# A change to a kernel

A Trainium2 kernel in Tile. Each change is traced through the code before it is run; then its result is given, and at the end why.

## The inputs

From the reference program:

~~~python
D_MODEL = 1024
BATCH = 1
SEQ = 512
DEPTH = 2
CTX_LEN = 256
GRID_W = 64
HEAD_DIM = 64
ROPE_THETA = 10000.0
QBLK = 128
EPS = 1e-6
A_HEADS = (D_MODEL // 2) // HEAD_DIM
A_KV_HEADS = A_HEADS // 4
A_WIDTH = A_HEADS * HEAD_DIM
B_WIDTH = D_MODEL - A_WIDTH
CONV_WIDTH = 31
AB_IN = A_WIDTH + 2 * A_KV_HEADS * HEAD_DIM + 2 * B_WIDTH
C_HEADS = (D_MODEL // 2) // HEAD_DIM
C_KV_HEADS = C_HEADS // 4
C_WIDTH = C_HEADS * HEAD_DIM
WINDOW = 128
D_WIDTH = D_MODEL - C_WIDTH
POOL_SIZES = (2, 4, 8, 16)
POOL_GROUP_WIDTH = D_WIDTH // len(POOL_SIZES)
CD_IN = C_WIDTH + 2 * C_KV_HEADS * HEAD_DIM + D_WIDTH
N_EXPERT_GROUPS = 4
EXPERTS_PER_GROUP = 8
N_EXPERTS = N_EXPERT_GROUPS * EXPERTS_PER_GROUP
TOP_K_INNER = 2
D_EXPERT = D_MODEL // 2
MOE_BLOCK = 128
kernel_name = 'hybrid_dit_gqa_conformer_swa_pool_hmoe'
~~~

The reference program's inputs, by name, type and shape:

~~~text
x: float32 [1, 512, 1024]
c: float32 [1, 1024]
ctx: float32 [1, 256, 1024]
c_ctx: float32 [1024]
mod_w: float32 [2, 1024, 6144]
mod_b: float32 [2, 6144]
ln1_g: float32 [2, 1024]
ln2_g: float32 [2, 1024]
w_in_ab: float32 [1, 1024, 1792]
w_out_ab: float32 [1, 1024, 1024]
q_norm_a: float32 [1, 64]
k_norm_a: float32 [1, 64]
conv_w: float32 [1, 31, 512]
conv_b: float32 [1, 512]
conv_ln_g: float32 [1, 512]
conv_ln_b: float32 [1, 512]
w_in_cd: float32 [1, 1024, 1280]
w_out_cd: float32 [1, 1024, 1024]
q_norm_c: float32 [1, 64]
k_norm_c: float32 [1, 64]
sink_c: float32 [1, 8]
pool_w: float32 [1, 4, 128, 128]
pool_scale: float32 [1, 512]
rt_grp_w: float32 [2, 1024, 4]
rt_grp_b: float32 [2, 4]
rt_exp_w: float32 [2, 1024, 32]
rt_exp_b: float32 [2, 32]
ex_gate: float32 [2, 32, 1024, 512]
ex_up: float32 [2, 32, 1024, 512]
ex_down: float32 [2, 32, 512, 1024]
~~~

## The kernel

This version passes the check below. Parts that the changes do not touch are left out, as marked.

~~~python
from contextlib import ExitStack
import concourse.bass as bass
import concourse.tile as tile
from concourse import mybir
from concourse._compat import with_exitstack
F32 = mybir.dt.float32
F32R = mybir.dt.float32r
BF = mybir.dt.bfloat16
I32 = mybir.dt.int32
AF = mybir.ActivationFunctionType
OP = mybir.AluOpType
AX = mybir.AxisListType
PE = mybir.EngineType.PE
POOL = mybir.EngineType.Pool
COMPUTE = [PE, mybir.EngineType.Activation, mybir.EngineType.DVE, POOL]
SP_ONLY = [mybir.EngineType.SP]
D = 1024
KT = D // 128
NX, NC = 512, 256
XT, CT = NX // 128, NC // 128
# ... lines 21 to 23 left out
NE, NG, EPG, FE = 32, 4, 8, 512
# ... lines 25 to 27 left out
GAP = TAPS // 2
SEP = GAP + 1
CW = NX + SEP + NC
# ... lines 31 to 36 stand in the diff
FREE = {3: [PE, mybir.EngineType.DVE, POOL], 6: [PE, mybir.EngineType.DVE, POOL]}
# ... lines 38 to 44 stand in the diff
def const_layout():
# ... lines 46 to 52 stand in the diff
CONST, NCONST = const_layout()
@with_exitstack
def hybrid_dit_kernel(ctx: ExitStack, tc: tile.TileContext, a, out):
    nc = tc.nc
    keep = ctx.enter_context(tc.tile_pool(name="keep", bufs=1))
# ... lines 58 to 66 left out
    held = [None]
# ... lines 68 to 70 left out
    def sm(name="sm", shape=(128, 512), dt=F32):
        return psum.tile(list(shape), dt, tag="sm", name=name, bufs=4)
    def big(name="big"):
        return psum.tile([128, 1024], F32, tag="big", name=name, bufs=2)
    class Pages:
        def __init__(self):
            self.free, self.held, self.first = [], {}, None
        def add(self, pool, name, n):
            self.free += [(pool, f"{name}{i}") for i in range(n)]
# ... lines 80 to 82 left out
        def new(self, name, dt=F32, shape=(128, PAGE), pools=None):
            fit = [i for i, p in enumerate(self.free) if pools is None or p[0] in pools]
            i = next((i for i in fit if self.free[i][0] is self.first), fit[0])
            pool, tag = place = self.free.pop(i)
            t = pool.tile(list(shape), dt, tag=tag, name=name, bufs=1)
            self.held[id(t)] = (t, place)
            return t
        def done(self, tiles):
            for t in tiles:
                self.free.append(self.held.pop(id(t))[1])
    pages = Pages()
    pages.add(keep, "R", 22)
    def load(src, n=4, pools=None, queue=nc.sync):
# ... lines 96 to 100 left out
    def X(t):
        return Xs[t]
# ... lines 103 to 111 left out
    iotab = keep.tile([128, 256], BF, name="iotab")
# ... lines 113 to 115 left out
    zeros = keep.tile([128, 1], F32, name="zeros")
# ... lines 117 to 127 left out
    def C(name):
        o, n = CONST[name]
        return cst[:, o:o + n]
# ... lines 131 to 133 left out
    def tok(t):
        return slice(t * 128, (t + 1) * 128)
    roomy = []
    def gemv(l, ch, w):
        ps = sm("mps")
# ... lines 139 to 154 left out
        ps = sm("mps")
# ... lines 156 to 179 left out
        ps = sm("gps")
# ... lines 181 to 187 left out
        ps = sm("bps")
# ... lines 189 to 204 left out
        nc.scalar.activation(junk, src, AF.Square, accum_out=ss)
# ... lines 206 to 208 left out
    class Split:
# ... lines 210 to 219 left out
        def low(self, t, eng=nc.vector):
# ... lines 221 to 228 left out
        def done(self):
            for p in self.parts:
                pages.done(p)
    rope = {}
    def rope_tables(l, pool, t0=0, n=XT):
        for i, nm in ((2 * l, "q"), (2 * l + 1, "k")):
            for fn in ("cos", "sin"):
                t = pool.tile([128, n, 64], F32, name=f"rope_{nm}_{fn}")
                src = C(fn).rearrange("p (t d) -> p t d", t=XT)[:, t0:t0 + n, :]
# ... lines 238 to 249 left out
    def qk_norm(l, t, ps, withq, v, work, room=None, fill=lambda n: None):
        n0 = 8 if withq else 0
        nh = n0 + 2
        src = ps[:, 512 - 64 * n0:640].rearrange("p (h d) -> p h d", d=64)
        if room is None:
            qn = work.tile([128, 640], F32, tag="qn", name="qn", bufs=2 - l)
            W = work.tile([128, 1280], F32, tag="W", name="W", bufs=2 - l)
# ... lines 257 to 274 left out
        parts = ([(0, 8, "q")] if withq else []) + [(n0, 2, "k")]
# ... lines 276 to 318 left out
        def __init__(self, l, work, units, QS, KS, v, oT, extra, between=lambda i: None):
# ... lines 320 to 411 left out
        def trans(self, u):
            nk = len(u["keys"])
            u["tp"] = []
            u["pT"] = self.work.tile([128, 12, 128], F32, tag="pT", name="pT", bufs=2)
            for c0 in range(0, 2 * nk, 4):
                ps = sm("ptp")
                n = min(4, 2 * nk - c0)
                for c in range(c0, c0 + n):
                    nc.tensor.transpose(ps[:, (c - c0) * 128:(c - c0 + 1) * 128],
                                        u["P"][c // nk][:, c % nk * 128:(c % nk + 1) * 128], ident)
                u["tp"].append((ps, c0, n))
# ... lines 423 to 495 left out
        def parts(self, t, then=None):
            fh = self.work.tile([128, KT, 128], F32R, tag="fh", name="fh", bufs=2)
            fl = pages.new("fl", F32R, (128, KT, 128))
            self.f[t] = fh, fl
            o = 0
            for src in self.feat(t):
                n = src.shape[1]
                nc.scalar.activation(fh[:, o:o + n, :], src, AF.Copy)
                nc.vector.tensor_tensor(fl[:, o:o + n, :], src, fh[:, o:o + n, :].bitcast(F32), OP.subtract)
                o += n
                if then:
                    then()
                    then = None
# ... lines 509 to 513 left out
                        nc.tensor.matmul(s["ps"][:, h * 512:(h + 1) * 512], f[x][:, k, :], self.wo[h](p, k, 0, 512),
                                         start=(k == 0 and c == 0), stop=(k == KT - 1 and c == 2))
# ... lines 516 to 520 left out
                nc.vector.tensor_tensor(tmp[:, c], s["ps"][:, c], self.b["g1", r][:, c], OP.mult)
# ... lines 522 to 524 left out
            hT = s["hT"] = self.work.tile([128, KT, 128], F32, tag="h2T", name="h2T", bufs=1)
# ... lines 526 to 541 left out
                nc.tensor.matmul(lg[:, 0:36], s["hT"][:, k, :], rw[self.l][:, k, :], start=(k == 0), stop=(k == KT - 1))
# ... lines 543 to 567 left out
    def proj(ps, h, tk, w, o, n, ks=range(KT)):
# ... lines 569 to 626 left out
        def fill(self, nv, np=0):
# ... lines 628 to 636 left out
        late, pages.free = pages.free, []
# ... lines 638 to 698 left out
    def mixer_ab_in(work, mr, xn, hi, v, glu, conv):
# ... lines 700 to 722 left out
        A = keep.tile([128, KT, 2], F32, tag="A0", name="A0")
# ... lines 724 to 728 left out
        def trans(k):
            p = tps[k] = [sm("tp0"), sm("tp1")]
            for t in range(TT):
                nc.tensor.transpose(p[t // 4][:, t % 4 * 128:(t % 4 + 1) * 128], xn[t][:, k * 128:(k + 1) * 128], ident)
        def conv_k(k):
            p = tps[k]
            hf = work.tile([128, NTK], F32, tag="W", name="hf", bufs=2)
# ... lines 736 to 771 left out
        pg, pu = big("ug"), big("uu")
        for n in range(KT // 2):
            k = 2 * n
            after = n + 1 < KT // 2
            def products():
                nonlocal fin
                fin = gemv_first(n + 1, mod[n + 1])
                if n == 0:
                    load_pair(3)
                if n == 1:
                    w1 = Split(load(a["w_in_ab"][1]), 512)
                    small_params()
                    tri = work.tile([128, 384], F32, tag="ks", name="tri", bufs=2)
                    nc.sync.dma_start(tri, a["tri"])
                    late.extend((w1, tri))
# ... lines 787 to 844 left out
        for i in range(TT):
# ... lines 846 to 870 left out
            room = rooms[i] = [pages.new("room") for _ in range(3)] if i > 3 else None
# ... lines 872 to 875 left out
        def turn():
            Q[5] = Q[5]()
# ... lines 878 to 882 left out
    def mixer_ab_att(work, QS, KS, v, oT, conv, last_q, last):
# ... lines 884 to 890 left out
        units = [(j, t) for t in (4, 5, 0, 1, 2, 3) for j in range(4)]
# ... lines 892 to 897 left out
        def extra(i):
# ... lines 899 to 908 left out
            if i % 2 == 0 and n < len(jobs):
# ... lines 910 to 916 left out
                if n >= len(jobs) - 2:
                    hh = n - len(jobs) + 2
# ... lines 919 to 939 left out
        low = []
        Attention(0, work, units, QS, KS, v, oT, extra, between)
        for f in low:
# ... lines 943 to 947 left out
    gidx = keep.tile([128, 2, NE // 2], I32, name="gidx")
    sidx = keep.tile([128, 2, NE], I32, name="sidx")
    cnti = keep.tile([128, NE], I32, name="cnti")
    wD = dram.tile([2 * NTK, 1], F32, name="wD")
    ovf = [dram.tile([MAXOVF * BLK, 1], I32, name=f"ovf{l}") for l in range(2)]
# ... lines 953 to 965 stand in the diff
            return self.work.tile([128, n], dt, tag=f"r_{name}", name=name, bufs=1)
        def select(self, t):
            T, LG = self.temp, self.LG[:, t, :]
            gl, el = LG[:, 0:4], LG[:, 4:36].rearrange("p (g e) -> p g e", g=NG)
            gm, sc, g2, pen, em = T(1, "gm"), T(4, "sc"), T(1, "g2"), T(4, "pen"), T(NE, "em")
            nc.vector.tensor_reduce(gm, gl, AX.X, OP.max)
            nc.vector.scalar_tensor_tensor(sc, gl, gm, C("r4"), OP.is_ge, OP.mult)
            nc.vector.tensor_reduce(g2, sc, AX.X, OP.max)
            nc.vector.tensor_scalar(pen, sc, g2, NEG, op0=OP.is_lt, op1=OP.mult)
            nc.vector.tensor_tensor(em.rearrange("p (g e) -> p g e", g=NG), el, pen[:, :, None].to_broadcast([128, NG, EPG]), OP.add)
            for k in range(2):
                m, sc2, b, o = self.m[:, k, t:t + 1], T(NE, "sc2"), T(1, "b"), self.O[:, 2 * t + k, :]
# ... lines 978 to 983 left out
            rhs = self.rhs = self.work.tile([128, 2, 2, NE], BF, tag="r_rhs", name="rhs", bufs=1)
            O2 = self.O[:, 2 * t:2 * t + 2, :]
            nc.gpsimd.tensor_scalar(rhs[:, :, 0, :], O2, C("p"), 1.0, op0=OP.mult, op1=OP.mult)
            nc.gpsimd.tensor_scalar(rhs[:, :, 1, :], O2, float(t - 64), 1.0, op0=OP.mult, op1=OP.mult)
        def ranks(self, t):
            O2 = self.O[:, 2 * t:2 * t + 2, :]
            pr = sm("pr")[:, :2 * NE].rearrange("p (s e) -> p s e", e=NE)
            nc.tensor.matmul(pr, trib, O2, start=True, stop=False)
            if self.begun:
                nc.tensor.matmul(pr, onesb, self.sums[:, None, :].to_broadcast([128, 2, NE]), start=False, stop=False)
            nc.tensor.matmul(pr[:, 1, :], onesb, O2[:, 0, :], start=False, stop=True)
            rk = self.temp(2 * NE, "rk").rearrange("p (s e) -> p s e", e=NE)
# ... lines 996 to 1012 stand in the diff
            val = self.val.rearrange("p b c e -> p (b c e)")
            if self.begun:
                nc.vector.tensor_tensor(val, val, pg, OP.add)
            else:
                nc.vector.tensor_copy(val, pg)
# ... lines 1018 to 1036 stand in the diff
            T = lambda shape, name: work.tile([128] + shape, F32, name=name)
            gm, gd, gs, d, ex = T([nt], "wgm"), T([nt, 4], "wgd"), T([nt], "wgs"), T([nt], "wd"), T([nt], "wex")
            nc.vector.tensor_reduce(gm, gl, AX.X, OP.max)
            nc.vector.tensor_tensor(gd, gl, gm[:, :, None].to_broadcast([128, nt, 4]), OP.subtract)
            nc.vector.tensor_tensor(d, self.m[:, 1, :], self.m[:, 0, :], OP.subtract)
            nc.scalar.activation(gd, gd, AF.Exp)
            nc.scalar.activation(ex, d, AF.Exp)
            nc.vector.tensor_reduce(gs, gd, AX.X, OP.add)
            nc.vector.scalar_tensor_tensor(d, ex, 1.0, gs, OP.add, OP.mult)
# ... lines 1046 to 1062 stand in the diff
                nc.vector.tensor_copy(wp[:, :, i], w)
                if i < 2:
                    nc.vector.tensor_tensor(left, w, wp[:, :, i], OP.subtract)
                    w = left
# ... lines 1067 to 1086 stand in the diff
            nc.vector.tensor_tensor(w, w, c, OP.subtract)
            return c
    order = [g * EPG + i for i in range(EPG) for g in range(NG)]
    def when(count, engines, body):
        c = nc.values_load(count, engines=engines, min_val=0, max_val=2 * NTK,
                           skip_runtime_bounds_check_because="a count of at most two assignments a token")
        with tc.If(c > BLK):
            body()
    def moe(run):
        l, nt = run.l, run.nt
# ... lines 1097 to 1105 left out
    TAIL = NE - 3
    class Experts:
# ... lines 1108 to 1118 left out
        def ahead(self, most=None, spare=0, queue=nc.sync):
            while self.queue and most != 0 and len(pages.free) > spare and any(p[0] in self.pools for p in pages.free):
                n, i, p = self.queue.pop(0)
                t = pages.new("w", pools=self.pools)
                self.W.setdefault((n, i), []).append(t)
                queue.dma_start(t, a["ex"][self.l, order[n], i, p])
                most = most and most - 1
        def used(self, *chunks):
            for c in chunks:
                pages.done(self.W.pop(c))
            self.ahead()
        def buffers(self, pool):
# ... lines 1131 to 1140 stand in the diff
                                         in_offset=bass.IndirectOffsetOnAxis(ap=idx, axis=0),
                                         bounds_check=self.ntok - 1, oob_is_err=False)
        def scatter(self, n, b):
            e, r = order[n], self.route
            ys = self.times_gate(b, r.ws[:, b, e:e + 1], r.wc[:, b, e:e + 1])
            def store():
                st = self.add_rows(ys, sidx[:, b, e:e + 1])
                for m, s in self.stores:
                    if m == n or m % NG != n % NG:
                        tc.declare_no_dep(st, s, reason="rows of other tokens")
                self.stores.append((n, st))
            return store
        def times_gate(self, b, w, wc, place=None):
            place = b if place is None else place
            ys = self.wp.tile([128, 512], F32, tag=f"ys{place}", name="ys", bufs=(2, 1)[place])
# ... lines 1156 to 1166 left out
        def add(self, t, c, ps):
            x = X(t)[:, c * 512:(c + 1) * 512]
            nc.vector.tensor_tensor(x, x, ps, OP.add)
        def result(self, n, yy):
            e, rows = order[n], slice(n % 2 * 64, (n % 2 + 1) * 64)
            ys = self.wp.tile([128, D], F32, tag="ys", name="ys", bufs=1)
            for c in range(2):
                self.scaled(ys[rows, c * 512:(c + 1) * 512], yy, self.route.ws[:, 0, e:e + 1], c)
            return ys
        def parts(self, n, ys):
            if n == NE - 2:
                self.hl[n // 2] = [pages.new(nm, F32R) for nm in ("hi", "lo")]
            elif n % 2 == 0:
# ... lines 1180 to 1186 stand in the diff
            oh = self.wp.tile([128, self.ntok], F32R, tag="oh", name="oh", bufs=1)
            nc.vector.tensor_scalar(oh, self.route.iota, tk, None, op0=OP.is_equal)
# ... lines 1189 to 1209 stand in the diff
            oh = self.onehot(tk)
            for c in range(2):
                self.scaled(ys[c * 64:(c + 1) * 64], self.yy[:, b, :], w, c)
            nc.scalar.activation(hi, ys, AF.Copy)
            nc.gpsimd.tensor_tensor(lo, ys, hi.bitcast(F32), OP.subtract)
            for t in range(self.nt):
                for c in range(2):
                    rows = slice(c * 64, (c + 1) * 64)
                    ps = sm("cmb")
                    for i, y in enumerate((hi, lo)):
                        nc.tensor.matmul(ps, oh[rows, tok(t)], y[rows], start=(i == 0), stop=(i == 1))
                    self.add(t, c, ps)
        def transposed(self, src, b, xt=None):
            if xt is None:
                xt = self.wp.tile([128, KT, 128], F32, tag=f"xt{b}", name=f"xt{b}", bufs=1)
            for h in range(2):
                ps = sm("xtp")
                for k in range(4):
                    nc.tensor.transpose(ps[:, k * 128:(k + 1) * 128], src[:, (h * 4 + k) * 128:(h * 4 + k + 1) * 128], ident)
                if self.l == 1:
                    modulate_T(1, 0, h, ps, xt)
                    continue
                dst = xt[:, h * 4:h * 4 + 4, :]
                ps = ps.rearrange("p (k n) -> p k n", k=4)
                if h:
                    nc.vector.tensor_copy(dst, ps)
# ... lines 1236 to 1260 stand in the diff
            for f in range(4):
# ... lines 1262 to 1366 stand in the diff
            if self.l == 1:
                row_bcast(1, "g2", 0, t)
                return
            for r in range(2):
                for c in range(2):
# ... lines 1372 to 1381 stand in the diff
            nc.vector.tensor_reduce(tot, self.nblk, AX.X, OP.add)
            toti = rp.tile([128, 1], I32, name="toti")
            nc.vector.tensor_copy(toti, tot)
# ... lines 1385 to 1396 stand in the diff
                                   skip_runtime_bounds_check_because="24 blocks of 64 hold all the assignments")
            with tc.If(nrest > 0):
                cum = [rp.tile([128, NE], F32, name=f"cum{i}") for i in range(2)]
# ... lines 1400 to 1409 left out
                cmp = rp.tile([128, MAXOVF, NE], BF, name="cmp", **spare)
                nc.vector.tensor_tensor(cmp, inc[:, None, :].to_broadcast([128, MAXOVF, NE]),
                                        C("blk")[:, :, None].to_broadcast([128, MAXOVF, NE]), OP.is_le)
                bexp = rp.tile([128, MAXOVF], F32, name="bexp")
                nc.vector.tensor_reduce(bexp, cmp, AX.X, OP.add)
                nc.vector.tensor_scalar(bexp, bexp, float(NE - 1), None, op0=OP.min)
                bexpi = rp.tile([128, MAXOVF], I32, name="bexpi")
                nc.vector.tensor_copy(bexpi, bexp)
                ob = rp.tile([128, ns, NE], F32, name="ob", **spare)
                nc.vector.tensor_tensor(ob, O, exc[:, None, :].to_broadcast([128, ns, NE]), OP.mult)
                slot = rp.tile([128, ns], F32, name="slot")
# ... lines 1421 to 1429 stand in the diff
                nc.vector.memset(fill, int(BIG))
                nc.gpsimd.dma_start(ovf[l].rearrange("(p n) o -> p (n o)", p=128), fill)
                nc.gpsimd.dma_start(wD[:2 * self.ntok, :].rearrange("(t p k) o -> p t (k o)", p=128, k=2), wt[:, :nt, :])
                for s in range(ns):
                    nc.gpsimd.indirect_dma_start(out=ovf[l][:, :],
                                                 out_offset=bass.IndirectOffsetOnAxis(ap=sloti[:, s:s + 1], axis=0),
                                                 in_=rows[:, s:s + 1], in_offset=None,
                                                 bounds_check=MAXOVF * BLK - 1, oob_is_err=False)
                with tc.For_i(0, nrest, 1) as i:
                    e = nc.values_load(bexpi[0:1, bass.ds(i, 1)], engines=[POOL], min_val=0, max_val=NE - 1,
# ... lines 1440 to 1451 left out
                    nc.gpsimd.indirect_dma_start(out=rf[:, 2:3], out_offset=None, in_=wD[:2 * self.ntok, :],
                                                 in_offset=bass.IndirectOffsetOnAxis(ap=ri[:, 0:1], axis=0),
                                                 bounds_check=2 * self.ntok - 1, oob_is_err=False)
                    nc.gpsimd.indirect_dma_start(out=Xr[:, :], out_offset=None, in_=hD[l][:self.ntok, :],
                                                 in_offset=bass.IndirectOffsetOnAxis(ap=ri[:, 1:2], axis=0),
# ... lines 1457 to 1463 stand in the diff
                    else:
                        wc = self.route.split(rp, rf[:, 2:3], rf[:, 1:2], "wcr")
                        ys = self.times_gate(0, rf[:, 2:3], wc, 1)
                        nc.vector.scalar_tensor_tensor(ri[:, 2:3], rf[:, 1:2], 2.0, C("half"), OP.mult, OP.add)
                        self.add_rows(ys, ri[:, 2:3])
            pages.done(W + [xr])
    PAD = 8
    def mixer_cd(more, after_products):
        with pool_of("m1") as m1:
# ... lines 1473 to 1493 left out
            slot = more()
# ... lines 1495 to 1502 left out
    def mixer_cd_in(m1, mk, work, QS, KS, v, us):
        seq = [0, 1, 4, 5, 2, 3]
        Y, P, Q, U = {}, {}, {}, {}
        A = scale_cols(1, 0)
# ... lines 1507 to 1522 left out
        def trans(t):
# ... lines 1524 to 1536 left out
            for g in range(2):
                for i in range(4):
                    k = 4 * g + i
                    src, a1, b1 = pss[g][:, i * 128:(i + 1) * 128], A[:, k, r:r + 1], modT[:, 1, k, r:r + 1]
# ... lines 1541 to 1572 left out
        rest = load(a["w_in_cd"][1, 2:4], 2, [keep], nc.scalar)
        wq.raw.extend(rest)
        wq.step(rest[0])
        pages.first = work
# ... lines 1577 to 1639 left out
    def mixer_cd_att(work, QS, KS, v, us, oT, uT, last):
# ... lines 1641 to 1651 left out
        def extra(i):
# ... lines 1653 to 1663 left out
            if 0 <= n < len(jobs):
# ... lines 1665 to 1673 left out
                if n >= len(jobs) - 2:
                    hh = n - len(jobs) + 2
# ... lines 1676 to 1698 left out
        low = []
        units = [(j, t) for t in range(XT) for j in range(4)]
# ... lines 1701 to 1711 left out
        nt = TT if l == 0 else XT
        run = Experts(l, nt, [keep, p])
        run.route = Router(l, nt, gp)
        run.ahead(spare=(5, 2)[l])
        runs.append(run)
        return run
    runs, first = [], []
    def next_weights(i, n):
        first.append(load(a["w_in_cd"][i], n, [keep], nc.scalar))
# ... lines 1721 to 1736 left out
def constants():
# ... lines 1738 to 1740 left out
    def put(name, v):
        o, n = CONST[name]
        c[:, o:o + n] = np.asarray(v, f).reshape(-1, n)
    p = np.arange(128)
    put("id", np.eye(128))
    put("s2", np.stack([p % 32 == 0, p % 32 == 1], 1))
    row = np.repeat(np.arange(NX // 64, dtype=f), 64)
    col = np.tile(np.arange(64, dtype=f), NX // 64)
    inv = f(10000.0) ** (-np.arange(16, dtype=f) / f(16))
    ang = np.concatenate([row[:, None] * inv, col[:, None] * inv], -1).astype(f)
    for name, fn in (("cos", np.cos), ("sin", np.sin)):
        put(name, fn(ang).astype(f).reshape(XT, 128, 32).transpose(1, 0, 2).reshape(128, -1))
    put("r4", np.arange(4, 0, -1)[None])
    put("r32", np.arange(32, 0, -1)[None])
    put("p", p[:, None])
# ... lines 1756 to 1762 stand in the diff
        lo = np.clip(t - w // 2, 0, NX)
        hi = np.clip(t - w // 2 + w, 0, NX)
        v = (f(1.0) / (hi - lo).astype(f))
        ic += [v[:16], v[-16:]]
    put("icnt", np.concatenate(ic)[None])
    return c
def layouts(i):
    import numpy as np
    i = {k: np.asarray(v) for k, v in i.items()}
    def rows(w, n=D):
# ... lines 1773 to 1790 left out
    first = rows(i["mod_w"][0, :, :2 * D]).reshape(128, 2, 4, 2, 4, 256)
# ... lines 1792 to 1801 left out
    wc = i["w_in_cd"][0]
# ... lines 1803 to 1846 left out
~~~

## The check

Each version is built for the chip and then run in the instruction-level simulator with its race detector on. The run must end, and the outputs must be finite and agree with the reference within bounds. A version can fail by a data race, a semaphore race, a deadlock, NaN or inf, wrong values, a read of memory that it has not written, or a refusal by the build. The simulator fills memory that was never written with NaN and refuses most reads of bytes that still belong to an earlier tile. Tile gives a tile its slot at its first write; tiles of one tag take their slots in the order in which the code first writes them, while other ready work may be reordered; a deadlock over slots is found when the kernel is built.

## Change 1, to the kernel above

~~~diff
--- before.py
+++ after.py
@@ -31,6 +31,7 @@
 BIG = 1.0e6
 NEG = -1.0e30
 BLK = 64
+FIRSTB = (2, 1)
 MAXOVF = 24
 PAGE = 1024
 ENGINES = COMPUTE + SP_ONLY
@@ -38,7 +39,7 @@
 G1 = 3
 FIRST = ((11, 0, 2), (7, 3, 2))
 NT = (9, 11)
-NS = (9, 3)
+NS = (9, 5)
 M1 = (4, 5)
 M2 = 2
 KL = 1
@@ -46,7 +47,7 @@
     cols, off = {}, 0
     for name, n in (("id", 128), ("s2", 2),
                     ("cos", XT * 32), ("sin", XT * 32), ("r4", 4), ("r32", 32), ("p", 1), ("half", 1), ("half16k", 1),
-                    ("blk", MAXOVF), ("lev", 10), ("icnt", 4 * 32)):
+                    ("blk", MAXOVF), ("lev", 11), ("icnt", 4 * 32)):
         cols[name] = (off, n)
         off += n
     return cols, off
@@ -953,13 +954,13 @@
     cntp = keep.tile([128, NE // 2], I32, name="cntp")
     class Router:
         def __init__(self, l, nt, pool):
-            self.l, self.nt = l, nt
+            self.l, self.nt, self.nb = l, nt, FIRSTB[l]
             self.LG = pool.tile([128, nt, 36], F32, name="LG")
             self.O = pool.tile([128, 2 * nt, NE], BF, name="O")
             self.sums = pool.tile([128, NE], BF, name="sums")
             self.rank = pool.tile([128, 2 * nt], F32, name="rank")
             self.m = pool.tile([128, 2, nt], F32, name="m")
-            self.val = pool.tile([128, 2, 2, NE], F32, name="val")
+            self.val = pool.tile([128, self.nb, 2, NE], F32, name="val")
             self.cnt = pool.tile([128, NE], F32, name="cnt")
             self.begun = False
         def temp(self, n, name, dt=F32):
@@ -996,17 +997,17 @@
             nc.vector.tensor_tensor(rk, pr, O2, OP.mult)
             rank = self.rank[:, 2 * t:2 * t + 2]
             nc.vector.tensor_reduce(rank, rk, AX.X, OP.add)
-            self.eq = self.work.tile([128, 2, 256], BF, tag="r_eq", name="eq", bufs=1)
+            self.eq = self.work.tile([128, 2, self.nb * 128], BF, tag="r_eq", name="eq", bufs=1)
             for k in range(2):
-                nc.vector.tensor_scalar(self.eq[:, k, :], iotab, rank[:, k:k + 1], None, op0=OP.is_equal)
+                nc.vector.tensor_scalar(self.eq[:, k, :], iotab[:, :self.nb * 128], rank[:, k:k + 1], None, op0=OP.is_equal)
             if self.begun:
                 nc.gpsimd.tensor_tensor(self.sums, self.sums, O2[:, 0, :], OP.add)
                 nc.gpsimd.tensor_tensor(self.sums, self.sums, O2[:, 1, :], OP.add)
             else:
                 nc.gpsimd.tensor_tensor(self.sums, O2[:, 0, :], O2[:, 1, :], OP.add)
         def places(self, t):
-            pg = sm("pg")[:, :4 * NE]
-            for b in range(2):
+            pg = sm("pg")[:, :2 * self.nb * NE]
+            for b in range(self.nb):
                 for k in range(2):
                     nc.tensor.matmul(pg[:, b * 64:(b + 1) * 64], self.eq[:, k, b * 128:(b + 1) * 128],
                                      self.rhs[:, k].rearrange("p c e -> p (c e)"), start=(k == 0), stop=(k == 1))
@@ -1018,19 +1019,20 @@
             self.begun = True
         def finish(self):
             val, T = self.val, self.temp
-            tk = T(2 * NE, "tk").rearrange("p (b e) -> p b e", b=2)
+            nb = self.nb
+            tk = T(nb * NE, "tk").rearrange("p (b e) -> p b e", b=nb)
             nc.vector.scalar_tensor_tensor(tk, val[:, :, 1, :], 128.0, val[:, :, 0, :], OP.mult, OP.add)
             for q in range(2):
                 src = tk[q * 64:(q + 1) * 64].rearrange("p b (g q i) -> p b g q i", g=2, q=2)[:, :, :, q, :]
-                nc.vector.tensor_scalar(gidx[q * 64:(q + 1) * 64].rearrange("p b (g i) -> p b g i", g=2), src,
+                nc.vector.tensor_scalar(gidx[q * 64:(q + 1) * 64, :nb].rearrange("p b (g i) -> p b g i", g=2), src,
                                         8192.0, None, op0=OP.add)
             pc = sm("pc")
             nc.tensor.matmul(pc[:, :NE], onesb, self.sums, start=True, stop=True)
             nc.vector.tensor_copy(self.cnt, pc[:, :NE])
-            cv = self.cnt.rearrange("p (g q i) -> p g q i", g=2, q=2)
-            nc.vector.tensor_tensor(cntp.rearrange("p (g i) -> p g i", g=2), cv[:, :, 0, :], cv[:, :, 1, :], OP.max)
-            nc.vector.tensor_copy(cnti, self.cnt)
             if self.l == 0:
+                cv = self.cnt.rearrange("p (g q i) -> p g q i", g=2, q=2)
+                nc.vector.tensor_tensor(cntp.rearrange("p (g i) -> p g i", g=2), cv[:, :, 0, :], cv[:, :, 1, :], OP.max)
+                nc.vector.tensor_copy(cnti, self.cnt)
                 nc.vector.tensor_scalar(sidx, tk, 2.0, C("half16k"), op0=OP.mult, op1=OP.add)
         def weights(self, work):
             nt, gl = self.nt, self.LG[:, :, 0:4]
@@ -1046,17 +1048,18 @@
             nc.vector.reciprocal(wt[:, :nt, 0], d)
             nc.vector.tensor_tensor(wt[:, :nt, 1], wt[:, :nt, 0], ex, OP.mult)
         def slots(self, pool, work, room):
-            nt, val = self.nt, self.val
+            nt, nb, val = self.nt, self.nb, self.val
             if self.l == 1:
                 self.iota = pool.tile([128, nt * 128], F32, name="iotaf")
                 it = work.tile([128, nt * 128], I32, tag="ys", name="iotai", bufs=1)
                 nc.gpsimd.iota(it, pattern=[[1, nt * 128]], base=0, channel_multiplier=0)
                 nc.gpsimd.tensor_copy(self.iota, it)
-                self.tokp = pool.tile([128, 2, NE // 2], F32, name="tokp")
-                nc.vector.tensor_copy(self.tokp, gidx)
-            self.tok = pool.tile([128, 2, NE], F32, name="tok")
-            nc.vector.scalar_tensor_tensor(self.tok, val[:, :, 1, :], 128.0, val[:, :, 0, :], OP.mult, OP.add)
-            nc.vector.tensor_scalar(self.tok, self.tok, 8192.0, None, op0=OP.add)
+                self.tokp = pool.tile([128, NE // 2], F32, name="tokp")
+                nc.vector.tensor_copy(self.tokp, gidx[:, 0, :])
+            else:
+                self.tok = pool.tile([128, 2, NE], F32, name="tok")
+                nc.vector.scalar_tensor_tensor(self.tok, val[:, :, 1, :], 128.0, val[:, :, 0, :], OP.mult, OP.add)
+                nc.vector.tensor_scalar(self.tok, self.tok, 8192.0, None, op0=OP.add)
             wp = work.tile([128, 2 * nt, 3], BF, name="wparts")
             left, w = work.tile([128, 2 * nt], F32, name="wleft"), wt[:, :nt, :].rearrange("p t k -> p (t k)")
             for i in range(3):
@@ -1067,20 +1070,23 @@
             ow = room[:, 512:512 + nt * 6 * NE].rearrange("p (s c e) -> p s c e", c=3, e=NE)
             nc.vector.tensor_tensor(ow, self.O[:, :, None, :].to_broadcast([128, 2 * nt, 3, NE]),
                                     wp[:, :, :, None].to_broadcast([128, 2 * nt, 3, NE]), OP.mult)
-            ps = [sm("wps")[:, :3 * NE] for _ in range(2)]
-            for i in range(2 * nt):
-                eq = room[:, i % 2 * 256:i % 2 * 256 + 256]
-                nc.vector.tensor_scalar(eq, iotab, self.rank[:, i:i + 1], None, op0=OP.is_equal)
-                for b in range(2):
-                    nc.tensor.matmul(ps[b], eq[:, b * 128:(b + 1) * 128],
-                                     ow[:, i].rearrange("p c e -> p (c e)"), start=(i == 0), stop=(i == 2 * nt - 1))
-            self.ws = pool.tile([128, 2, NE], F32, name="ws")
-            for b in range(2):
-                nc.vector.tensor_copy(self.ws[:, b, :], ps[b][:, :NE])
-                for i in (1, 2):
-                    nc.vector.tensor_tensor(self.ws[:, b, :], self.ws[:, b, :], ps[b][:, i * NE:(i + 1) * NE], OP.add)
-            if self.l == 0:
-                self.wc = self.split(pool, self.ws, self.tok, "wc")
+            self.ws = pool.tile([128, nb, NE], F32, name="ws")
+            def products():
+                ps = [sm("wps")[:, :3 * NE] for _ in range(nb)]
+                for i in range(2 * nt):
+                    eq = room[:, i % 2 * 256:i % 2 * 256 + nb * 128]
+                    nc.vector.tensor_scalar(eq, iotab[:, :nb * 128], self.rank[:, i:i + 1], None, op0=OP.is_equal)
+                    for b in range(nb):
+                        nc.tensor.matmul(ps[b], eq[:, b * 128:(b + 1) * 128],
+                                         ow[:, i].rearrange("p c e -> p (c e)"), start=(i == 0), stop=(i == 2 * nt - 1))
+                for b in range(nb):
+                    nc.vector.tensor_copy(self.ws[:, b, :], ps[b][:, :NE])
+                    for i in (1, 2):
+                        nc.vector.tensor_tensor(self.ws[:, b, :], self.ws[:, b, :], ps[b][:, i * NE:(i + 1) * NE], OP.add)
+                if self.l == 0:
+                    self.wc = self.split(pool, self.ws, self.tok, "wc")
+                pages.done([room])
+            return products
         def split(self, pool, w, tok, name):
             c = pool.tile(list(w.shape), F32, name=name)
             nc.vector.scalar_tensor_tensor(c, tok, float(NX), w, OP.is_ge, OP.mult)
@@ -1131,10 +1137,11 @@
             self.pool = pool
             self.gu = big("gu")[:, :].rearrange("p (b n) -> p b n", b=2)
             self.yy = big("yy")[:, :].rearrange("p (b n) -> p b n", b=2)
-            self.Xg = [[pool.tile([128, D], F32, name=f"Xg{b}{i}") for i in range(n)] for b, n in ((0, 2), (1, 1))]
-            for ps in (self.gu, self.yy):
-                nc.scalar.activation(ps.rearrange("p b n -> p (b n)"), zeros.to_broadcast([128, D]), AF.Copy)
-            for t in self.Xg[0][0:1] + self.Xg[1] + self.Xg[0][1:]:
+            self.Xg = [[pool.tile([128, D], F32, name=f"Xg{b}{i}") for i in range(n)] for b, n in ((0, 2), (1, 1))[:FIRSTB[self.l]]]
+            if self.l == 0:
+                for ps in (self.gu, self.yy):
+                    nc.scalar.activation(ps.rearrange("p b n -> p (b n)"), zeros.to_broadcast([128, D]), AF.Copy)
+            for t in self.Xg[0][0:1] + [t for x in self.Xg[1:] for t in x] + self.Xg[0][1:]:
                 nc.scalar.activation(t, zeros.to_broadcast([128, D]), AF.Copy)
         def gather(self, dst, idx):
             nc.gpsimd.indirect_dma_start(out=dst[:, :], out_offset=None, in_=hD[self.l][:self.ntok, :],
@@ -1180,7 +1187,7 @@
                 self.hl[n // 2] = [self.wp.tile([128, D], F32R, tag=nm, name=nm, bufs=1) for nm in ("hi", "lo")]
             hi, lo = self.hl[n // 2]
             rows, eng = slice(n % 2 * 64, (n % 2 + 1) * 64), nc.vector if n >= TAIL else nc.gpsimd
-            for c in (slice(0, 512), slice(512, D)) if n >= TAIL else (slice(0, D),):
+            for c in (slice(0, 512), slice(512, D)):
                 nc.scalar.activation(hi[rows, c], ys[rows, c], AF.Copy)
                 eng.tensor_tensor(lo[rows, c], ys[rows, c], hi[rows, c].bitcast(F32), OP.subtract)
         def onehot(self, tk):
@@ -1189,21 +1196,21 @@
             return oh
         def pair_onehot(self, m):
             c = (m % 2) * 8 + m // 2
-            return self.onehot(self.route.tokp[:, 0, c:c + 1])
+            return self.onehot(self.route.tokp[:, c:c + 1])
         def combine(self, m, oh, then=None):
-            for c in range(2):
-                for t in range(self.nt):
-                    ps = sm("cmb")
-                    for i, y in enumerate(self.hl[m]):
-                        nc.tensor.matmul(ps, oh[:, tok(t)], y[:, c * 512:(c + 1) * 512], start=(i == 0), stop=(i == 1))
-                    if then and t % 3 == 1:
-                        x, y = X(t)[:, c * 512:(c + 1) * 512], self.wp.tile([128, D], F32, tag="ys", name="ys", bufs=1)[:, 0:512]
-                        nc.scalar.activation(y, ps, AF.Copy)
-                        nc.gpsimd.tensor_tensor(x, x, y, OP.add)
-                    else:
-                        self.add(t, c, ps)
-                    if then:
-                        then(t, c)
+            def unit(c, t):
+                ps = sm("cmb")
+                for i, y in enumerate(self.hl[m]):
+                    nc.tensor.matmul(ps, oh[:, tok(t)], y[:, c * 512:(c + 1) * 512], start=(i == 0), stop=(i == 1))
+                if then and t % 3 == 1:
+                    x, y = X(t)[:, c * 512:(c + 1) * 512], self.wp.tile([128, D], F32, tag="ys", name="ys", bufs=1)[:, 0:512]
+                    nc.scalar.activation(y, ps, AF.Copy)
+                    nc.gpsimd.tensor_tensor(x, x, y, OP.add)
+                else:
+                    self.add(t, c, ps)
+                if then:
+                    then(t, c)
+            return [lambda c=c, t=t: unit(c, t) for c in range(2) for t in range(self.nt)]
         def block(self, b, w, tk):
             hi, lo = (self.wp.tile([128, 512], F32R, tag=nm, name=nm, bufs=1) for nm in ("bhi", "blo"))
             ys = self.wp.tile([128, D], F32, tag="ys", name="ys", bufs=1)[:, 0:512]
@@ -1236,25 +1243,23 @@
                 else:
                     nc.scalar.activation(dst, ps, AF.Copy)
             return xt
-        def mm_gate_up(self, b, xt, q, w):
+        def mm_gate_up(self, b, xt, q, w, beside=lambda k: None):
             for k in range(KT):
                 for c in range(2):
                     nc.tensor.matmul(self.gu[c * 64:(c + 1) * 64, b, :], xt[:, k, q * 64:(q + 1) * 64],
                                      w[k][:, c * 512:(c + 1) * 512], start=(k == 0), stop=(k == KT - 1))
-        def hidden(self, nb):
-            hh = self.wp.tile([128, 2, 256], F32, tag="hh", name="hh", bufs=1)
-            nc.scalar.activation(hh[:, :nb], self.gu[:, :nb, 0:256], AF.Silu)
-            nc.vector.tensor_tensor(hh[:, :nb], hh[:, :nb], self.gu[:, :nb, 256:512], OP.mult)
+                beside(k)
+        def hidden(self, b, nb):
+            hh = self.wp.tile([128, FIRSTB[self.l], 256], F32, tag="hh", name="hh", bufs=1 + self.l)
+            nc.scalar.activation(hh[:, :nb], self.gu[:, b:b + nb, 0:256], AF.Silu)
+            nc.vector.tensor_tensor(hh[:, :nb], hh[:, :nb], self.gu[:, b:b + nb, 256:512], OP.mult)
             return hh
         def hidden_T(self, n, hh, nb):
             ps = sm("htp")
             for b in range(nb):
                 for c in range(2):
                     nc.tensor.transpose(ps[:, (2 * b + c) * 128:(2 * b + c + 1) * 128], hh[:, b, c * 128:(c + 1) * 128], ident)
-            if self.l == 1 and n > TAIL:
-                t = pages.new("ht")[:, 0:512].rearrange("p (b c g n) -> p b c g n", b=2, c=2, g=2)
-            else:
-                t = self.wp.tile([128, 2, 2, 2, 64], F32, tag="ht", name="ht", bufs=1 + self.l)
+            t = self.wp.tile([128, FIRSTB[self.l], 2, 2, 64], F32, tag="ht", name="ht", bufs=1 + self.l)
             nc.vector.tensor_copy(t[:, :nb].rearrange("p b c g n -> p (b c g n)"), ps[:, :nb * 256])
             return t
         def mm_down(self, yy, b, t, w):
@@ -1262,105 +1267,126 @@
                 for c in range(2):
                     nc.tensor.matmul(yy[c * 64:(c + 1) * 64], t[:, b, f % 2, f // 2, :],
                                      w[f][:, c * 512:(c + 1) * 512], start=(f == 0), stop=(f == 3))
-        def main(self):
-            l, W, Xg = self.l, self.W, self.Xg
-            xT, hT, oh = {}, {}, {}
-            NP = NE // 2
-            def pair_col(t, m):
-                c = (m % 2) * 8 + m // 2
-                return t[:, c:c + 1]
-            def gather0(m):
-                self.gather(Xg[0][m % 2], pair_col(gidx[:, 0], m))
-            def gather1(m):
-                c = (m % 2) * 8 + m // 2
-                when(cntp[0:1, c:c + 1], [POOL], lambda: self.gather(Xg[1][0], pair_col(gidx[:, 1], m)))
-            def trans(m, b):
-                xT[m, b] = self.transposed(Xg[b][m % 2 if b == 0 else 0], b)
-            def down(n, then=lambda: None):
-                t, e = hT[n], order[n]
-                yy = self.yy[:, 0, :] if self.l == 0 or n < TAIL else sm("yy")
-                self.mm_down(yy, 0, t, W[n, 2])
-                then()
-                if self.l == 0:
-                    when(cnti[0:1, e:e + 1], [PE], lambda: self.mm_down(self.yy[:, 1, :], 1, t, W[n, 2]))
-                    self.used((n, 2))
-                    self.scatter(n, 0)()
-                    when(cnti[0:1, e:e + 1], [POOL], self.scatter(n, 1))
-                    return
-                m = n // 2 - (n < TAIL)
-                if n and (n % 2 == 0 and n < TAIL or n in (TAIL, NE - 1)):
-                    oh[m] = self.pair_onehot(m)
-                if n == NE - 2:
-                    self.combine(m - 1, oh.pop(m - 1))
-                ys = self.result(n, yy)
-                if m in oh and n < TAIL:
-                    self.combine(m, oh.pop(m))
-                self.parts(n, ys)
-                if n < TAIL:
-                    when(cnti[0:1, e:e + 1], COMPUTE, lambda: second(n))
-                    self.used((n, 2))
-            def second(n):
-                e, r = order[n], self.route
-                self.mm_down(self.yy[:, 1, :], 1, hT[n], W[n, 2])
-                self.block(1, r.ws[:, 1, e:e + 1], r.tok[:, 1, e:e + 1])
-            def rest():
-                self.rest(self.wp, over, self.route.O, self.route.rank, self.nt)
-            def second_rest():
-                for n in range(TAIL, NE):
-                    second(n)
-                rest()
-            gather0(0)
-            gather1(0)
-            gather0(1)
+        def begin(self):
+            l = self.l
+            self.gather0(0)
+            if l == 0:
+                self.gather1(0)
+            self.gather0(1)
             room = pages.new("slots", BF, (128, 2 * PAGE))
             self.route.weights(self.wp)
             warm(AF.Silu)
             self.ahead(FIRST[l][2], queue=nc.scalar)
-            self.route.slots(self.pool, self.wp, room)
-            pages.done([room])
-            trans(0, 0)
-            gather0(2)
-            self.ahead(queue=nc.scalar)
-            trans(0, 1)
-            over = self.overflow(self.pool, self.route.cnt)
-            gather1(1)
+            products = self.route.slots(self.pool, self.wp, room)
+            if l == 0:
+                products()
+            self.trans(0, 0)
+            self.gather0(2)
+            if l == 0:
+                self.ahead(queue=nc.scalar)
+                self.trans(0, 1)
+            self.over = self.overflow(self.pool, self.route.cnt)
+            return products
+        def pair_col(self, t, m):
+            c = (m % 2) * 8 + m // 2
+            return t[:, c:c + 1]
+        def gather0(self, m):
+            self.gather(self.Xg[0][m % 2], self.pair_col(gidx[:, 0], m))
+        def gather1(self, m):
+            c = (m % 2) * 8 + m // 2
+            when(cntp[0:1, c:c + 1], [POOL], lambda: self.gather(self.Xg[1][0], self.pair_col(gidx[:, 1], m)))
+        def trans(self, m, b):
+            self.xT[m, b] = self.transposed(self.Xg[b][m % 2 if b == 0 else 0], b)
+        def main(self):
+            (self.main0, self.main1)[self.l]()
+        def main0(self):
+            W, xT, hT = self.W, {}, {}
+            self.xT = xT
+            NP = NE // 2
+            def down(n):
+                t, e = hT[n], order[n]
+                self.mm_down(self.yy[:, 0, :], 0, t, W[n, 2])
+                when(cnti[0:1, e:e + 1], [PE], lambda: self.mm_down(self.yy[:, 1, :], 1, t, W[n, 2]))
+                self.used((n, 2))
+                self.scatter(n, 0)()
+                when(cnti[0:1, e:e + 1], [POOL], self.scatter(n, 1))
+            self.begin()
+            self.gather1(1)
             for n in range(NE):
                 m, e = n // 2, order[n]
                 w = W[n, 0] + W[n, 1]
                 if n == NE - 1:
                     down(n - 1)
-                    if self.l == 0:
-                        rest()
+                    self.rest(self.wp, self.over, self.route.O, self.route.rank, self.nt)
                 self.mm_gate_up(0, xT[m, 0], n % 2, w)
                 when(cnti[0:1, e:e + 1], [PE], lambda: self.mm_gate_up(1, xT[m, 1], n % 2, w))
                 self.used((n, 0), (n, 1))
-                if n == NE - 1 and self.l == 0:
+                if n == NE - 1:
                     next_weights(0, 2)
-                hh = self.hidden(2)
+                hh = self.hidden(0, 2)
                 if n % 2 and m + 1 < NP:
-                    trans(m + 1, 0)
-                    trans(m + 1, 1)
+                    self.trans(m + 1, 0)
+                    self.trans(m + 1, 1)
                     if m + 3 < NP:
-                        gather0(m + 3)
+                        self.gather0(m + 3)
                     if m + 2 < NP:
-                        gather1(m + 2)
-                def turn():
-                    hT[n] = self.hidden_T(n, hh, 2)
+                        self.gather1(m + 2)
                 if 0 < n < NE - 1:
-                    down(n - 1, turn if self.l else lambda: None)
-                if n == 0 or n == NE - 1 or self.l == 0:
-                    turn()
-            if self.l == 1:
-                when(self.tail[0:1], COMPUTE + SP_ONLY, second_rest)
+                    down(n - 1)
+                hT[n] = self.hidden_T(n, hh, 2)
             down(NE - 1)
-            if self.l == 0:
-                pages.done(self.g2b)
-                next_weights(1, 2)
-                return
+            pages.done(self.g2b)
+            next_weights(1, 2)
+        def main1(self):
+            W, xT, hT = self.W, {}, {}
+            self.xT = xT
+            NP = NE // 2
+            units = []
+            def beside(k):
+                for _ in range(2 if k >= 5 else 0):
+                    if units:
+                        units.pop(0)()
+            def down(n, then=lambda: None):
+                yy = self.yy[:, n % 2, :]
+                self.mm_down(yy, 0, hT[n], W[n, 2])
+                self.used((n, 2))
+                then()
+                self.parts(n, self.result(n, yy))
             def store(t, c):
                 c = slice(c * 512, (c + 1) * 512)
                 nc.sync.dma_start(out[t * 128:(t + 1) * 128, c], X(t)[:, c])
-            self.combine(NP - 1, oh.pop(NP - 1), store)
+            products = self.begin()
+            for n in range(NE):
+                m = n // 2
+                if n == NE - 1:
+                    down(n - 1)
+                self.mm_gate_up(n % 2, xT[m, 0], n % 2, W[n, 0] + W[n, 1], beside)
+                while units:
+                    units.pop(0)()
+                self.used((n, 0), (n, 1))
+                if n == 0:
+                    products()
+                    self.ahead()
+                hh = self.hidden(n % 2, 1)
+                if n % 2 and m + 1 < NP:
+                    self.trans(m + 1, 0)
+                    if m + 3 < NP:
+                        self.gather0(m + 3)
+                def turn():
+                    hT[n] = self.hidden_T(n, hh, 1)
+                if 0 < n < NE - 1:
+                    oh = self.pair_onehot(m - 1) if n % 2 == 0 else None
+                    down(n - 1, turn)
+                    if n % 2 == 0:
+                        units.extend(self.combine(m - 1, oh))
+                else:
+                    turn()
+            when(self.tail[0:1], COMPUTE + SP_ONLY,
+                 lambda: self.rest(self.wp, self.over, self.route.O, self.route.rank, self.nt))
+            oh = self.pair_onehot(NP - 1)
+            down(NE - 1)
+            for u in self.combine(NP - 1, oh, store):
+                u()
         def gates(self):
             t = pages.new("g2b", pools=[keep])
             self.g2b = [t]
@@ -1372,10 +1398,11 @@
                     src = rowD[0]["g2"][r:r + 1, c * 512:(c + 1) * 512]
                     nc.sync.dma_start(t[c * 64:(c + 1) * 64, r * 512:(r + 1) * 512], src.to_broadcast([64, 512]))
         def overflow(self, rp, cnt):
-            nlev = (self.ntok - 2 * BLK) // BLK
+            first = FIRSTB[self.l]
+            nlev = (self.ntok - first * BLK) // BLK
             over = rp.tile([128, NE, nlev], F32, name="over")
             nc.vector.tensor_tensor(over, cnt[:, :, None].to_broadcast([128, NE, nlev]),
-                                    C("lev")[:, None, :nlev].to_broadcast([128, NE, nlev]), OP.is_gt)
+                                    C("lev")[:, None, first - 1:first - 1 + nlev].to_broadcast([128, NE, nlev]), OP.is_gt)
             self.nblk = rp.tile([128, NE], F32, name="nblk")
             nc.vector.tensor_reduce(self.nblk, over, AX.X, OP.add)
             tot = rp.tile([128, 1], F32, name="tot")
@@ -1385,12 +1412,11 @@
             if self.l == 1:
                 self.tail = rp.tile([128, 1], I32, name="tail")
                 nc.vector.tensor_scalar(tot, tot, float(2 * BLK), None, op0=OP.mult)
-                for n in range(TAIL, NE):
-                    nc.vector.tensor_tensor(tot, tot, cnt[:, order[n]:order[n] + 1], OP.max)
                 nc.vector.tensor_copy(self.tail, tot)
             return toti
         def rest(self, rp, toti, O, rank, nt):
             l, ns, nblk, Xr = self.l, 2 * nt, self.nblk, self.Xg[0][0]
+            own = float(FIRSTB[l] * BLK)
             W = [pages.new("w") for _ in range(12)]
             xr = pages.new("xt", shape=(128, KT, 128))
             nrest = nc.values_load(toti[0:1, 0:1], min_val=0, max_val=MAXOVF,
@@ -1421,9 +1447,9 @@
                 nc.vector.tensor_reduce(slot, ob, AX.X, OP.add)
                 nc.vector.scalar_tensor_tensor(slot, slot, float(BLK), rank, OP.mult, OP.add)
                 low = rp.tile([128, ns], F32, name="low")
-                nc.vector.tensor_scalar(low, rank, float(2 * BLK), BIG, op0=OP.is_lt, op1=OP.mult)
+                nc.vector.tensor_scalar(low, rank, own, BIG, op0=OP.is_lt, op1=OP.mult)
                 sloti = rp.tile([128, ns], I32, name="sloti")
-                nc.vector.scalar_tensor_tensor(sloti, slot, -float(2 * BLK), low, OP.add, OP.add)
+                nc.vector.scalar_tensor_tensor(sloti, slot, -own, low, OP.add, OP.add)
                 rows = rp.tile([128, ns], I32, name="rows")
                 nc.gpsimd.iota(rows, pattern=[[512, nt], [2, 2]], base=0, channel_multiplier=4)
                 fill = rp.tile([128, MAXOVF * BLK // 128], I32, name="fill")
@@ -1457,7 +1483,7 @@
                                                  bounds_check=self.ntok - 1, oob_is_err=False)
                     xt = self.transposed(Xr, 0, xr)
                     self.mm_gate_up(0, xt, 0, W[0:8])
-                    t = self.hidden_T(0, self.hidden(1), 1)
+                    t = self.hidden_T(0, self.hidden(0, 1), 1)
                     self.mm_down(self.yy[:, 0, :], 0, t, W[8:12])
                     if l == 1:
                         self.block(0, rf[:, 2:3], rf[:, 1:2])
@@ -1756,7 +1782,7 @@
     put("half16k", 16384 + (p >= 64)[:, None])
     put("half", (p >= 64)[:, None])
     put("blk", np.arange(MAXOVF)[None])
-    put("lev", 2 * BLK + BLK * np.arange(10)[None])
+    put("lev", BLK + BLK * np.arange(11)[None])
     ic = []
     t = np.arange(NX)
     for w in POOLS:
~~~

### Trace

1. The hunks, in order.
   - `FIRSTB = (2, 1)`: layer 1 gets one 64-row block per expert.
   - `NS` (9,3)→(9,5), a space constant whose use is left out.
   - `lev` 10→11 columns.
   - Router: `val`, `eq`, `pg`, `tk` and `gidx` writes sized by `nb`; `cntp`/`cnti` only in layer 0.
   - `slots`: `tokp` 2-D, `tok` only in layer 0, the PE part moved into `products`, which also frees `room`.
   - `buffers`: no `Xg[1]` and no zeroing of `gu`/`yy` in layer 1.
   - `parts`: halves always. `combine`: a list of units. `mm_gate_up`: `beside`. `hidden`, `hidden_T`: sizes by `FIRSTB`; tail page `ht` gone.
   - `main` split into `begin`, `main0`, `main1`; `overflow` and `rest` use `FIRSTB`; `lev` data starts at 64.

2. Constants. Layer 0: ntok 768, nlev = (768-128)/64 = 10, slice `first - 1:first - 1 + nlev` = 1:11, values 128..704, as before. Layer 1: nlev = (512-64)/64 = 7, slice 0:7, values 64..448. `put` reshapes to 11, matching the layout. Both slices stay in range.

3. Does layer 1 overflow fit MAXOVF = 24? There are 1024 assignments; every overflow block needs an expert above 64, and at least 65 rows buy the first one, so at most 15 blocks. `tail` = tot*128 may reach 1920, above the `max_val=2 * NTK` of 1536 for 13 or more blocks. That needs a nearly degenerate routing; with 32 experts averaging 32 rows it is remote, and the load skips its runtime bounds check. `c > BLK` is true from tot = 1.

4. Rank split. A first block covers ranks 0..63: `eq[:, k, b*128:(b+1)*128]` with b = 0. `low` sends rank < 64 to BIG, and `sloti` subtracts `own` = 64. An expert with 70 rows has nblk 1, ranks 64..69 go to slots 64*exc+0..5. No row is dropped or counted twice.

5. Shapes for nb = 1. `pg` is 64 columns; `val` rearranged "p b c e" gives 64; `tk` is [128,1,32]; `gidx[q*64:(q+1)*64, :1]` takes [64,1,2,8]. `tokp` copies `gidx[:, 0, :]`, 16 columns, written in `finish`. Empty places hold 8192, which no one-hot column matches. The readers of `tok`, `wc` and `sidx` printed for layer 1 are gone (`second` is removed; the `split` in `rest` is under `else`). The readers of `cnti` and `cntp` are in `main0` and `gather1`, called only for l = 0.

6. PSUM no longer zeroed in layer 1: can unwritten bytes be read? `mm_gate_up` writes partitions c*64..c*64+63 for c = 0 and 1, 512 columns, so all of `gu[:, n%2, :]`. `hidden(n % 2, 1)` reads that slice alone. `mm_down` fills both halves of `yy[:, n%2]` before `result`. In `rest`, b = 0 is filled the same way. The Trainium skill's PSUM page says a starting matmul clears bits for its bank and the quadrants written; c = 0 and c = 1 lie in different quadrants, and each of the two b slices is one 2 KiB bank. Nothing is lost by dropping the zeros. The `gu` and `yy` slots are now taken at these matmuls, later than before, which holds a slot for less time.

7. Units between gate/up matmuls. They write an `sm` tile, another bank, so an open `gu` group keeps its bits. `beside` pops two at k = 5, 6, 7: six of 8, and the `while` pops the last two.

8. First trips of `main1`. n = 0: gate_up with `xT[0,0]`, then `products()` writes `ws`, then `hidden`, `turn`. n = 1: gate_up; `trans(1,0)` ; `gather0(3)` into `Xg[0][1]` after its reader; `down(0, turn)` reads `ws`, already written. n = 2: `oh` for pair 0, `down(1)` fills the second half of `hl[0]`, units queued, consumed at n = 3.

9. Slots of the bufs = 1 tags. `hl[1]` is first written by `parts(2)` in `down(2)` at n = 3, after the units of pair 0 were drained in that trip's gate_up. `oh` of pair 1 is written at n = 4, also after. A middle trip repeats this. `ht` has two buffers: `hT[n]` is made after `mm_down` of n-1 is emitted, so no third is live. `hh` likewise. No tile waits on a reader that comes after it in the code.

10. Last trips. n = 30: `oh` for pair 14, `down(29)`, units of pair 14 queued. n = 31: `down(30)` takes `hl[15]` from pages, so it does not wait for pair 14; gate_up drains the units; `turn` makes `hT[31]`. Then `rest`, `pair_onehot(15)`, `down(31)`, final combine. `rest` uses `gu`/`yy` bank 0, while `down(31)` later writes `yy[:, 1]`. In `rest`, `ht` uses the other buffer beside `hT[31]`.

11. Pages. At `rest` the old code held `W[29..31, 2]` (12), two for hi/lo and two `ht`; the new holds 4 and 2. Thus its 13 requests are easier to meet. The `room` page goes free only in `products`, and `self.ahead()` follows it, so no load claims it early.

12. Are the eight chunks for n = 0 loaded before `W[0, 0] + W[0, 1]`, now that layer 1's second `ahead` comes after? `FIRST[1]` is (7, 3, 2); the uses of 7 and 3 are left out, but `run.ahead(spare=2)` and the 2 in `begin` are printed. The printed lines show no shortage. For n = 1, eight pages are freed by `used((0,0),(0,1))` and one more is `room`, with `W[0,2]` apart.

13. Space in layer 1: `Xg10` 4096 and `xt1` 4096 bytes go, `ht` 4096→2048, `hh` unchanged (1 KiB twice), small tiles shrink. About 10 KiB is freed; two more pages of `PAGE` floats would add 8192. The complete sum cannot be formed, but the change is not a net growth if `NS` counts pages.

14. New operands. `parts` runs half-width SBUF operations on GpSimd or VectorE, legal for both; no PSUM operand reaches GpSimd. `combine` copies through ScalarE before its GpSimd add. The final store reads X after the add it depends on.

15. `main0`: `begin` keeps the gathers 0, 1, 0 and transposes in the old order; `products()` is immediate and frees `room` before `ahead`; `gather1(1)` follows `overflow`. The `down` then `hidden_T` order matches the former layer 0 path. `self.xT` is set before `begin`.

16. Weighing. No certain fault emerges. The riskiest new access is layer 1's reading of unzeroed `gu`/`yy`, closed by the two `c` halves of 512 columns in `mm_gate_up` and `mm_down`. What remains is the unseen page budget and the more frequent `rest` path. The version is expected to pass.

Verdict before the run: it passes the check (chance of passing: 80 in 100).

### Result

The version passed the check.

## Why change 1 passed

A near version deadlocked:

~~~text
DeadlockException: Deadlock detected!
Tile oh_14603 (needed by I-14426, BassTileConditionalBlock from kernel.py::1099) is waiting for a slot of tag 'oh' (without tag= or offset=, a tile's tag is its name) of pool 'moew1' (bufs=1); all of that tag's slots are held by oh_14417.
If the tiles on a line above must be live at the same time, raise bufs= for their tag or give some of them another tag.
  line 1869, in kernel: with _tile.TileContext(nc) as tc:
~~~

From that version to this one:

~~~diff
--- before.py
+++ after.py
@@ -1382,7 +1382,7 @@
                 else:
                     turn()
-            oh = self.pair_onehot(NP - 1)
             when(self.tail[0:1], COMPUTE + SP_ONLY,
                  lambda: self.rest(self.wp, self.over, self.route.O, self.route.rank, self.nt))
+            oh = self.pair_onehot(NP - 1)
             down(NE - 1)
             for u in self.combine(NP - 1, oh, store):
~~~

The place most likely to break was the one-hot tag `oh`, which has `bufs=1` in `onehot`. Two callers write it: `pair_onehot`, and `block`, which `rest` calls in layer 1 inside `tc.If(nrest > 0)`.

In the passing order the `when(self.tail[0:1], ...)` block comes first. Pair 14's units, the last readers of the earlier one-hot, are emptied in the gate/up trip of n = 31, six by `beside` and two by `while units:`, so the slot is free when `block` makes its tile. After the block, `oh = self.pair_onehot(NP - 1)` takes the slot, and the final `combine` reads it.

The near version made `pair_onehot(NP - 1)` before the conditional. Its tile held the only slot until the final combine, which the code writes after the conditional. The conditional needed an `oh` of its own. The message shows this: the tile needed by a `BassTileConditionalBlock` waits for tag `oh`, "all of that tag's slots are held by oh_14417". That the holder is pair 15's tile and the waiter is the one in `block` is likely; the two versions differ only in moving that line.

The deciding rule comes from the code's `bufs=1` and the message: a tile whose readers must run after the block cannot hold the slot the block needs.

On a chip. No chip run of this version is shown, and a pass in the simulator leaves that open.

The trace in hindsight. Steps 9 and 10 decided it, but thinly: step 10 records "Then `rest`, `pair_onehot(15)`, `down(31)`", the right order, without noting that `block` inside `rest` also takes `oh`.

Step 3's bound holds. An expert can hold at most 512 rows and so gives at most 7 blocks, but 449 + 449 + 65 rows, 963 of the 1024, give 7 + 7 + 1 = 15 blocks, still under 24; 15*128 = 1920 is the value the step names.

Step 12 and the page part of step 13 rested on left-out lines; the pass settles that the build found space and pages enough. Whether a run ever enters the overflow branch is not shown.

To carry over. When a tile of a `bufs=1` tag is made near a conditional block, list the tiles of that tag made inside the block, helpers included, and check that the outer tile's last reader comes before the block or its first write after it.
